# A change to a kernel

A Trainium2 kernel in raw Bass. Each change is traced through the code before it is run; then its result is given, and at the end why.

## The inputs

From the reference program:

~~~python
D_MODEL = 1024
BATCH = 1
SEQ = 256
DEPTH = 2
PLE_DIM = 256
MLA_HEADS = 8
MLA_NOPE = 64
MLA_ROPE = 32
MLA_V = 64
MLA_QK = MLA_NOPE + MLA_ROPE
MLA_Q_LORA = 384
MLA_KV_LORA = 128
ROPE_THETA = 10000.0
Q_BLOCK = 128
FNET_GROUPS = 4
GQA_Q_HEADS = 8
GQA_KV_HEADS = 2
GQA_GROUP = GQA_Q_HEADS // GQA_KV_HEADS
GQA_HEAD_DIM = 64
WINDOW = 128
WIN_BLOCK = 128
FFN_DIM = -(-8 * D_MODEL // (3 * 256)) * 256
RMS_EPS = 1e-6
IN_SPLITS = (MLA_Q_LORA, MLA_KV_LORA, MLA_ROPE,
             GQA_Q_HEADS * GQA_HEAD_DIM, GQA_KV_HEADS * GQA_HEAD_DIM, GQA_KV_HEADS * GQA_HEAD_DIM,
             D_MODEL, D_MODEL, D_MODEL)
IN_COLS = sum(IN_SPLITS)
N_HEADS = 16
HEAD_DIM = 64
ATTN_DIM = N_HEADS * HEAD_DIM
ROT_DIM = HEAD_DIM // 4
ROPE_THETA_2 = 500000.0
D_FF = 2816
FFN_RESIDUAL_WEIGHT = 0.5
N_A_LAYERS = DEPTH // 2
N_B_LAYERS = DEPTH - N_A_LAYERS
DILATION_PAIRS = ((128, 1), (512, 4), (2048, 16))
MOBA_BLOCK = 256
MOBA_TOPK = 3
MOBA_Q_CHUNK = 32
def setup_inputs(seed=0):
    out = dict(first_inputs(seed))
    for name, value in second_inputs(seed + 1).items():
        if name != "x":
            out[name + "_2"] = value
    return out
def setup_inputs(seed=0):
    import zlib
    import numpy as np
    out = dict(_drawn_inputs(seed))
    spreads = {}
    factors = {'mla_q_norm': 3.635,
     'gqa_sink': 5.743,
     'ffn1_norm_2': 8.0,
     'mix_norm_2': 8.0,
     'ffn2_norm_2': 8.0,
     'kv_norm_2': 8.0,
     'final_norm_2': 2.727}
    for name, (base, spread) in spreads.items():
        noise = np.random.default_rng([zlib.crc32(name.encode()), seed]).standard_normal(out[name].shape)
        drawn = base * np.exp(spread * noise) if base else spread * noise
        out[name] = __import__('jax').numpy.asarray(drawn.astype(out[name].dtype))
    for name, factor in factors.items():
        out[name] = (out[name] * factor).astype(out[name].dtype)
    return out
~~~

## The kernel

This version passes the check below. Parts that the changes do not touch are left out, as marked.

~~~python
import math
from contextlib import ExitStack
import numpy as np
import concourse.bass as bass
from concourse import mybir
P = 128
S = 256
T = S // P
D = 1024
DT = D // P
DEPTH = 2
PLE = 256
EPS = 1e-6
H1 = 8
NOPE, ROPE, VD = 64, 32, 64
QK = NOPE + ROPE
Q_LORA, KV_LORA = 384, 128
LORA = Q_LORA + KV_LORA
G_HD, G_KV = 64, 2
# ... lines 20 to 26 left out
Z_CUTS = (0, 512, 1024, Z_SMALL)
FFN = 2816
CH = 256
NCH = FFN // CH
H2, HD2, ROT = 16, 64, 16
THETA2 = 500000.0
WINDOWS = ((128, 1), (512, 4), (2048, 16))
SLOTS = 3
UW = 2048
BIG = 1e30
# ... lines 37 to 44 left out
U_Z, U_UQ, U_UKV, U_DFT = 0, 6, 8, 9
U_GATE_B, U_BR_B, U_GATE_A, U_BR_A, U_GATE_C, U_BR_C = 10, 14, 18, 22, 24, 28
U_OUT, U_PROJ, U_FFN, U_PGATE, UNITS1 = 30, 34, 35, 68, 72
UNITS_FFN = 3 * NCH
SPIN = "va"
def runs(*parts):
    return "".join(k * n for k, n in parts)
HALF1 = runs(("v", 6), ("a", 4), ("a", 2), ("v", 12), ("a", 4), ("v", 4), ("a", 2), ("v", 2),
# ... lines 53 to 59 stand in the diff
    0, 4, 6, 8, 10, 14, 18, 34, 36, 40, 44, 66)
TURN_FFN2 = ("v", 4 + 2 * NCH)
TURN2 = runs(TURN_FFN2, ("v", 4), ("a", 4), ("v", 4), ("a", 16), TURN_FFN2, ("v", 4),
             TURN_FFN2, ("v", 4), ("v", 4), ("a", 4), ("a", 16), TURN_FFN2)
SCORE1 = runs(("a", H1), ("v", H1))
SCORE2 = runs(("v", 2 * H2))
CLASSES = {
    "half": (HALF1, HALF2),
    "turn": (TURN1, TURN2),
    "score": (SCORE1, SCORE2),
# ... lines 70 to 72 left out
PROBS = 3
# ... lines 74 to 77 left out
PER_LAYER = dict(
    landed=32 * UNITS1 // SLOTS, hi=UNITS1, lo=UNITS1,
    half_done=len(HALF1), turn_done=len(TURN1), score_done=2 * H1, gu_done=2 * NCH, pair_done=H1,
# ... lines 81 to 83 left out
    q_ready=1, k_ready=1, kc_ready=1, shift=2 * H1, expd=H1, probs=2 * H1, alibi=H1,
# ... lines 85 to 91 left out
def unit_ends():
    used = 0
# ... lines 94 to 98 left out
    def wide(units, hf):
        return [*plain(units - 1), ("half_done", hf + 2)]
    def ffn(gu, hf):
        out = [*plain(1), ("gu_done", gu + 2)]
        for c in range(1, NCH):
            out += [*plain(1), ("gu_done", gu + 2 * c + 2), *plain(1)]
        return [*out, ("half_done", hf + 2)]
    one = []
    for c in range(3):
        one += [*plain(1), ("half_done", HF_Z + 2 * c + 2)]
    one += [("half_done", HF_UQ + 2), ("half_done", HF_UQ + 4), ("half_done", HF_UKV + 2)]
    one += [("half_done", HF_F + 3 * FGROUPS)]
    for c in range(4):
        one += [*plain(1), ("half_done", HF_GB + 2 * c + 2)]
    for units, hf in ((4, HF_GA), (2, HF_BA), (4, HF_GC), (2, HF_BC),
                      (4, HF_OUT), (1, HF_PROJ)):
        one += wide(units, hf)
# ... lines 116 to 126 stand in the diff
    def __init__(self):
        self.layer = None
        self.chunk = None
    def at(self, name, n):
        key = {"landed": "landed", "gain_in": "gain_in"}.get(name.rstrip("0123456789"), name)
        per = PER_LAYER[key]
        if self.layer is None:
            v = DEPTH * per + n
        elif n >= 0:
            v = self.layer * per + n
# ... lines 137 to 142 left out
    def read(self, cls, k):
        one, two = CLASSES[cls]
# ... lines 145 to 157 left out
def two_blocks(nc, A, out):
    ctx = ExitStack()
    with ctx:
        def sb(name, shape, dt=F32):
            return ctx.enter_context(nc.sbuf_tensor(name, shape, dt))
# ... lines 163 to 165 left out
        raw = sb("raw", [P, SLOTS, UW])
        whi = sb("whi", [P, SLOTS, UW], F32R)
        wlo = sb("wlo", [P, SLOTS, UW], F32R)
        xs = sb("xs", [P, T, D])
        h = sb("h", [P, T * D])
        act_hi = sb("act_hi", [P, DT, S], F32R)
        act_lo = sb("act_lo", [P, DT, S], F32R)
# ... lines 173 to 177 left out
        probT = sb("probT", [P, 2, T, S])
# ... lines 179 to 195 left out
        with block1:
            def b1(name, shape, dt=F32):
                return block1.enter_context(nc.sbuf_tensor(name, shape, dt))
# ... lines 199 to 218 left out
        with block2:
            def b2(name, shape, dt=F32):
                return block2.enter_context(nc.sbuf_tensor(name, shape, dt))
# ... lines 222 to 228 left out
        ps = ctx.enter_context(nc.psum_tensor("ps", [P, 8, 512], F32))
# ... lines 230 to 237 left out
        def sem(name):
            if name not in sems:
                sems[name] = ctx.enter_context(nc.semaphore(name))
            return sems[name]
# ... lines 242 to 250 left out
        def u_view(buf, u, kts, cols):
            return buf[:, u % SLOTS, 0:kts * cols].rearrange("p (k n) -> p k n", k=kts)
# ... lines 253 to 260 left out
        def _(sp):
            w = Place()
            def load(u, parts):
                sp.wait_ge(sem("lo"), w.at("lo", u - SLOTS + 1))
                assert len(parts) == 2
                for dst, src in parts:
                    sp.dma_start(dst, src).then_inc(landed[u % SLOTS], 16)
            def block(name, li, k0, kts, n0, cols):
                src = A[name][bass.ds(li, 1), k0 * P:(k0 + kts) * P, n0:n0 + cols]
                return src.rearrange("a (k p) n -> p (a k) n", p=P)
            def wide(u, name, li, k0, n0=0):
                v = u_view(raw, u, 2, D)
                load(u, [(v[:, k:k + 1, :], block(name, li, k0 + k, 1, n0, D)) for k in range(2)])
            def ffn_units(u, names, li):
# ... lines 275 to 282 left out
                def down(u, row0):
                    v = u_view(raw, u, 2, D)
                    parts = []
                    for k in range(2):
                        src = A[wd][bass.ds(li, 1), bass.ds(row0 + k * P, P), :]
# ... lines 288 to 305 left out
            sp.dma_start(xs[:, :, :], A["x"][0, :, :].rearrange("(t p) n -> p t n", p=P)).then_inc(s_in["x"], 16)
            with sp.Fori(0, DEPTH) as li:
                w.layer = li
                for c in range(3):
                    n0, cols = Z_CUTS[c], Z_CUTS[c + 1] - Z_CUTS[c]
# ... lines 311 to 313 left out
                for j in range(2):
                    cols = H1 * QK // 2
# ... lines 316 to 328 left out
                for u0, g0, br, name, tiles in ((U_GATE_A, 0, U_BR_A, "w_branch_a", 4),
# ... lines 330 to 332 left out
                    for j in range(tiles // 2):
                        wide(br + j, name, li, 2 * j)
                for j in range(4):
                    wide(U_OUT + j, "w_out", li, 2 * j)
                wide(U_PROJ, "w_ple_proj", li, 0)
                ffn_units(U_FFN, ("w_ffn_gate", "w_ffn_up", "w_ffn_down"), li)
                for j in range(4):
                    wide(U_PGATE + j, "w_ple_gate", li, 2 * j)
            w.layer = None
            u = 0
            ffn1 = ("ffn1_w_gate_2", "ffn1_w_up_2", "ffn1_w_down_2")
# ... lines 344 to 370 stand in the diff
            ffn_units(u, ffn2, 1)
            for t in range(T):
# ... lines 373 to 376 left out
        def _(pe):
            w = Place()
            def free_before(cls, k):
                _, name, n = w.read(cls, k - 2)
                pe.wait_ge(sem(name), w.at(name, n))
            def was_read(cls, k):
                _, name, n = w.read(cls, k)
                pe.wait_ge(sem(name), w.at(name, n))
            def unit_there(u):
                pe.wait_ge(sem("lo"), w.at("lo", u + 1))
            def product(outs, hi, lo, whs, wls, start, stop):
                for o, a in zip(outs, whs):
                    nc.tensor.matmul(o, hi, a, start=start, stop=False)
                for o, a in zip(outs, wls):
                    nc.tensor.matmul(o, hi, a, start=False, stop=False)
                for o, a in zip(outs, whs):
                    last = nc.tensor.matmul(o, lo, a, start=False, stop=stop)
                return last
            def turn(k, src, n, rows=P, dst=None):
                free_before("turn", k)
                bank = ps[:, 2 + k % 2, :]
# ... lines 398 to 404 left out
            def rows(k, name, n, src=None, ahead=AHEAD_TWO):
                src = ht if src is None else src
# ... lines 407 to 419 left out
            def wide_job(u, units, hf, hi, lo, ready=None, late=None):
                for j0 in range(0, units, 2):
                    for t in range(T):
                        for j in range(j0, min(j0 + 2, units)):
# ... lines 424 to 429 left out
                            vh, vl = u_view(whi, u + j, 2, D), u_view(wlo, u + j, 2, D)
                            for k in range(2):
                                kt = 2 * j + k
# ... lines 433 to 439 left out
                            if j == units - 1:
                                last.then_inc(sem("half_done"), 1)
                            elif t == T - 1:
                                last.then_inc(sem("used"), 1)
            def ffn(u, gu, tn, hf, ready):
                def gate_up(u, gu, ready=None):
                    def tile(t):
                        free_before("gu", gu + t)
                        for j in range(2):
# ... lines 449 to 458 left out
                            if t == T - 1 and j == 0:
                                last.then_inc(sem("used"), 1)
# ... lines 461 to 466 left out
                def down(u, tn, tiles=range(T), start=False, stop=False):
                    unit_there(u)
                    vh, vl = u_view(whi, u, 2, D), u_view(wlo, u, 2, D)
                    for t in tiles:
# ... lines 471 to 479 left out
                        if stop:
                            last.then_inc(sem("half_done"), 1)
                    if not stop and t == T - 1:
                        last.then_inc(sem("used"), 1)
# ... lines 484 to 505 left out
                turn_hidden(gu, tn, tiles=(1,))
                down(u + 3, tn, stop=True)
            def head(i, sc, tn, q, k, v, causal):
                rows = q[0].shape[0]
                def score():
                    free_before("score", sc)
                    for t in range(T):
                        cols = (t + 1) * P if causal else S
                        last = nc.tensor.matmul(ps[:, sc % 2, t * S:t * S + cols], q[t], k[:, 0:cols],
                                                start=True, stop=True)
                    last.then_inc(sem("score_done"), 1)
                def turn_probs():
                    free_before("turn", tn)
                    pe.wait_ge(sem("probs"), w.at("probs", sc + 1))
                    for kt in range(T):
                        for t in range(kt if causal else 0, T):
                            last = nc.tensor.transpose(ps[:, 2 + tn % 2, kt * S + t * P:kt * S + (t + 1) * P],
                                                       prob[:, sc % PROBS, t, kt * P:(kt + 1) * P], ident[:, :])
                    last.then_inc(sem("turn_done"), 1)
                def output():
                    pair, odd = sc // 2, sc % 2
                    if not odd:
                        free_before("pair", pair)
# ... lines 529 to 552 stand in the diff
                heads[0][0]()
                others[0]()
                for s in range(n):
# ... lines 556 to 564 left out
            def layer1():
                ready, turn_first = rows(TN_MIX, "h_ready", 0, ahead=AHEAD_ONE)
                turn_first(0)
                for c in range(3):
                    cols = Z_CUTS[c + 1] - Z_CUTS[c]
                    for t in range(T):
# ... lines 571 to 575 left out
                        for j in range(2):
# ... lines 577 to 579 left out
                            vh, vl = u_view(whi, u, 4, cols), u_view(wlo, u, 4, cols)
                            for k in range(4):
                                kt = 4 * j + k
# ... lines 583 to 587 left out
                            if t == T - 1 and j == 0:
                                last.then_inc(sem("used"), 1)
                        last.then_inc(sem("half_done"), 1)
                cols = H1 * QK // 2
                for j in range(2):
                    u = U_UQ + j
                    unit_there(u)
                    vh, vl = u_view(whi, u, 3, cols), u_view(wlo, u, 3, cols)
                    for t in range(T):
# ... lines 597 to 603 left out
                        last.then_inc(sem("half_done"), 1)
# ... lines 605 to 611 left out
                vh, vl = u_view(whi, U_UKV, 1, D), u_view(wlo, U_UKV, 1, D)
                for t in range(T):
# ... lines 614 to 618 left out
                    last.then_inc(sem("half_done"), 1)
                dh, dl = u_view(whi, U_DFT, 2, 3 * S), u_view(wlo, U_DFT, 2, 3 * S)
                def over_width(g):
                    for t in range(T):
# ... lines 623 to 628 left out
                        last.then_inc(sem("half_done"), 1)
# ... lines 630 to 642 left out
                    last.then_inc(sem("half_done"), 1)
                unit_there(U_DFT)
                over_width(0)
                pe.wait_ge(sem("q_ready"), w.at("q_ready", 1))
# ... lines 647 to 649 left out
                pe.wait_ge(sem("k_ready"), w.at("k_ready", 1))
# ... lines 651 to 679 left out
                            last.then_inc(sem("half_done"), 1)
                    if j == 0:
                        last.then_inc(sem("used"), 1)
# ... lines 683 to 734 left out
            def wide_here(hi, lo, ready=None):
                nonlocal u, hf
                wide_job(u, 4, hf, hi, lo, ready)
                u, hf = u + 4, hf + 2
# ... lines 739 to 748 left out
            def beside(steps, ready=None):
                def call(t, kt):
                    if ready is not None:
                        ready(t, kt)
                    if (t, kt) in steps:
                        steps[t, kt]()
                return call
            def heads_here(sc):
                nonlocal tn
                heads = []
                for i in range(H2):
                    part = slice(HD2 * (i % 2), HD2 * (i % 2 + 1))
                    heads.append(head(i, sc + i, tn + i, halves2(qT2[part, i // 2, :]), kT2[part, i // 2, :],
# ... lines 762 to 774 stand in the diff
            wide_here(act_hi, act_lo, beside({(0, 4 + e): lambda e=e: turn_q(e) for e in range(4)}))
            turn_k, last_k = head_turner("k_ready", 1, k2)
            heads = heads_here(0)
            def first_score():
# ... lines 779 to 789 stand in the diff
            ready = h_rows()
            turn_k, last_k = head_turner("k_ready", 2, k2)
# ... lines 792 to 802 stand in the diff
        def soft_of(i):
            return [soft[:, n, i % 4, :] for n in range(5)]
        @blk.scalar
        def _(act):
            w = Place()
            done = [0]
            def split(n):
                for _ in range(n):
                    u = done[0]
                    if w.layer is None and u == len(ENDS2):
                        return
                    act.wait_ge(landed[u % SLOTS], w.at(f"landed{u % SLOTS}", 32 * (u // SLOTS + 1)))
                    if not at_start:
                        name, k = w.end_of(u - SLOTS)
                        act.wait_ge(sem(name), w.at(name, k))
                    words = unit_words(u) if w.layer is not None else UW
                    nc.scalar.activation(whi[:, u % SLOTS, 0:words], raw[:, u % SLOTS, 0:words], ACT.Copy)\
                        .then_inc(sem("hi"), 1)
                    done[0] += 1
            def turned_hi(k, dst, n=4):
                act.wait_ge(sem("turn_done"), w.at("turn_done", k + 1))
                nc.scalar.activation(dst, ps[:, 2 + k % 2, 0:n * P].rearrange("p (j c) -> p j c", j=n),
                                     ACT.Copy).then_inc(sem("turn_hi"), 1)
            def turned_copy(k, dst, n=4, rows=P):
                act.wait_ge(sem("turn_done"), w.at("turn_done", k + 1))
                nc.scalar.activation(dst, ps[0:rows, 2 + k % 2, 0:n * P].rearrange("p (j c) -> p j c", j=n),
                                     ACT.Copy).then_inc(sem("turn_read_a"), 1)
# ... lines 830 to 833 left out
            def half_there(hf):
                act.wait_ge(sem("half_done"), w.at("half_done", hf + 1))
            def half_bank(hf, banks=1):
                return ps[:, 4 + 2 * (hf % 2):4 + 2 * (hf % 2) + banks, :].rearrange("p b n -> p (b n)")
# ... lines 838 to 843 left out
            def ffn(gu, tn, silu_n):
                def silu(gu, t, tn=None):
# ... lines 846 to 848 left out
                    nc.scalar.activation(hid[:, t, :], ps[:, t, 0:CH], ACT.Silu).then_inc(sem("silu"), 1)
# ... lines 850 to 878 left out
            def exps(i, scale=None, sink_h=None, causal=False):
                _, nm, sm, _, es = soft_of(i)
                if causal:
                    _, name, k = w.read("score", i)
                    act.wait_ge(sem(name), w.at(name, k))
                else:
                    act.wait_ge(sem("shift"), w.at("shift", i + 1))
                if sink_h is not None:
                    nc.scalar.activation(es, nm, ACT.Exp, bias=sink[:, sink_h:sink_h + 1])
                for t in range(T):
                    cols = (t + 1) * P if causal else S
                    src = prob[:, i % PROBS, t, 0:cols] if scale is None else ps[:, i % 2, t * S:t * S + cols]
                    last = nc.scalar.activation(prob[:, i % PROBS, t, 0:cols], src, ACT.Exp, bias=nm[:, t:t + 1],
                                                scale=scale or (-1.0 if causal else 1.0),
                                                accum_out=sm[:, t:t + 1])
                last.then_inc(sem("expd" if scale is None else "score_read_a"), 1)
            def probs_turned(sc, tn, causal):
                act.wait_ge(sem("turn_done"), w.at("turn_done", tn + 1))
                bank = ps[:, 2 + tn % 2, :].rearrange("p (k n) -> p k n", k=T)
                if causal:
                    nc.scalar.activation(probT[:, sc % 2, 0, :], bank[:, 0, :], ACT.Copy)
                    nc.scalar.activation(probT[:, sc % 2, 1, P:S], bank[:, 1, P:S], ACT.Copy)\
                        .then_inc(sem("turn_read_a"), 1)
                else:
# ... lines 903 to 909 stand in the diff
                for t in range(T):
                    act.wait_ge(sem("half_read_v"), w.at("half_read_v", HF_Z + t + 1))
# ... lines 912 to 917 left out
                cols = H1 * QK // 2
                for j in range(2):
                    for t in range(T):
                        half_there(HF_UQ + 2 * j + t)
                        nc.scalar.activation(h[:, t * 2 * cols + j * cols:t * 2 * cols + (j + 1) * cols],
                                             half_bank(HF_UQ + 2 * j + t)[:, 0:cols], ACT.Copy)\
                            .then_inc(sem("half_read_a"), 1)
# ... lines 925 to 928 left out
                for t in range(T):
# ... lines 930 to 932 left out
                    nc.scalar.activation(v1[:, t, :, :], kv[:, :, NOPE:NOPE + VD], ACT.Copy)\
                        .then_inc(sem("half_read_a"), 1)
                def width_hi(g):
                    for t in range(T):
                        hf = HF_F + 3 * g + t
                        half_there(hf)
                        nc.scalar.activation(fa_hi[:, t, :], half_bank(hf), ACT.Copy).then_inc(sem("half_hi"), 1)
# ... lines 940 to 955 left out
                def other(x):
# ... lines 957 to 965 left out
                    if x in (1, 3):
                        for t in range(T):
                            half_there(HF_GB + x - 1 + t)
                            n0 = x // 2 * (D // 2)
                            nc.scalar.activation(gate[:, t, n0:n0 + D // 2], half_bank(HF_GB + x - 1 + t),
                                                 ACT.Sigmoid).then_inc(sem("half_read_a"), 1)
# ... lines 972 to 991 left out
                            .then_inc(sem("half_read_a"), 1)
# ... lines 993 to 1005 left out
                        .then_inc(sem("half_read_a"), 1)
# ... lines 1007 to 1030 left out
                def gate_e(t):
                    half_there(HF_PG + t)
                    nc.scalar.activation(ht[:, t, :], half_bank(HF_PG + t, 2), ACT.Sigmoid)\
                        .then_inc(sem("half_read_a"), 1)
# ... lines 1035 to 1046 left out
            act.dma_start(posk[:, :], A["positions"][0:1, :].partition_broadcast(P).rearrange("p a n -> p (a n)")).then_inc(s_in["pos"], 16)
# ... lines 1048 to 1050 left out
            act.dma_start(freq[:, :], A["freq1"][0:1, :].partition_broadcast(P).rearrange("p a n -> p (a n)")).then_inc(s_in["pos"], 16)
            act.dma_start(cs2[:, :, :, :], A["trig2"][:, :, :].rearrange("c (t p) n -> p c t n", p=P)).then_inc(s_in["const"], 16)
# ... lines 1053 to 1074 left out
            def next_rows(early=0, again=False, dst=act_hi):
# ... lines 1076 to 1081 left out
                turned_rows_hi(tn, (1,), dst)
# ... lines 1083 to 1085 left out
                        square_tile(hv - T, t)
                    sq += T
            def ffn_here():
# ... lines 1089 to 1118 stand in the diff
                        pair = (s - 2) // 2
# ... lines 1120 to 1126 stand in the diff
            next_rows()
# ... lines 1128 to 1139 stand in the diff
            next_rows(again=True, dst=o2_hi)
            copy_out(k2, late=True)
            turned_rows_hi(tn, (0,))
            split(1)
            turned_rows_hi(tn, (1,))
            tn += 4
            ffn_here()
# ... lines 1147 to 1155 stand in the diff
            for t in range(T):
                square_tile(hv - T, t)
        @blk.vector
        def _(dve):
# ... lines 1160 to 1166 left out
            def split(n):
                for _ in range(n):
                    u = done[0]
                    if w.layer is None and u == len(ENDS2):
                        return
                    dve.wait_ge(sem("hi"), w.at("hi", u + 1))
                    words = unit_words(u) if w.layer is not None else UW
                    nc.vector.tensor_tensor(wlo[:, u % SLOTS, 0:words], raw[:, u % SLOTS, 0:words],
                                            whi[:, u % SLOTS, 0:words].bitcast(F32), ALU.subtract)\
                        .then_inc(sem("lo"), 1)
                    done[0] += 1
            def rest(dst, src, hi):
                return nc.vector.tensor_tensor(dst, src, hi.bitcast(F32), ALU.subtract)
# ... lines 1180 to 1194 left out
            def half_there(hf):
                dve.wait_ge(sem("half_done"), w.at("half_done", hf + 1))
            def half_bank(hf, banks=1):
                return ps[:, 4 + 2 * (hf % 2):4 + 2 * (hf % 2) + banks, :].rearrange("p b n -> p (b n)")
# ... lines 1199 to 1204 left out
            def ffn(gu, tn):
                def times_up(gu, t):
                    dve.wait_ge(sem("silu"), w.at("silu", gu + t + 1))
                    nc.vector.tensor_tensor(hid[:, t, :], hid[:, t, :], ps[:, t, CH:2 * CH], ALU.mult)\
                        .then_inc(sem("gu_read_v"), 1)
                def hidden_lo(tn, tiles=range(T)):
                    for t in tiles:
                        at = (slice(None), slice(None), slice(t * P, (t + 1) * P))
                        turned_lo(tn + t, hid_lo[at], hid_hi[at], CH // P)
                def chunk(gu, tn):
                    times_up(gu, 0)
                    hidden_lo(tn)
                    split(1)
                    times_up(gu, 1)
                    split(2)
                times_up(gu, 0)
                split(1)
                times_up(gu, 1)
                split(1)
                chunk(gu + 2, tn)
                with dve.Fori(0, NCH - 3) as i:
                    w.chunk = i
                    chunk(gu + 4, tn + 2)
                w.chunk = None
                done[0] += 3 * (NCH - 4)
                hi_n[0] += T * (NCH - 4)
                gu, tn = gu + 2 * (NCH - 1), tn + 2 * (NCH - 1)
                hidden_lo(tn - T)
                times_up(gu, 0)
                hidden_lo(tn, (0,))
                split(1)
                times_up(gu, 1)
                split(1)
                hidden_lo(tn, (1,))
            def shifts(i, add=None, scale=1.0, sink_h=None, causal=False):
# ... lines 1240 to 1249 left out
                if sink_h is None:
                    for t in range(T):
                        cols = (t + 1) * P if causal else S
# ... lines 1253 to 1258 left out
                for t in range(T):
                    cols = (t + 1) * P if causal else S
# ... lines 1261 to 1269 left out
            def normalise(i, ready, with_sink=False, causal=False):
# ... lines 1271 to 1275 left out
                for t in range(T):
                    cols = (t + 1) * P if causal else S
                    last = nc.vector.tensor_scalar(prob[:, i % PROBS, t, 0:cols], prob[:, i % PROBS, t, 0:cols],
                                                   rs[:, t:t + 1], None, ALU.mult)
# ... lines 1280 to 1286 stand in the diff
                dve.wait_ge(sem(name), w.at(name, k))
                nc.vector.tensor_tensor(xs[:, t, :], xs[:, t, :], ht[:, t, :], ALU.add)\
# ... lines 1289 to 1292 left out
            def layer1():
                nonlocal half_hi
                half_hi = 0
                turned_rows_lo(TN_MIX, 1)
                def z_half(c, t):
                    hf = HF_Z + 2 * c + t
                    n0, cols = Z_CUTS[c], Z_CUTS[c + 1] - Z_CUTS[c]
# ... lines 1300 to 1367 left out
                        dve.wait_ge(sem("lo"), w.at("lo", done[0]))
# ... lines 1369 to 1497 left out
            def add_and_norm(scale=None, lo=act_lo, hi=act_hi):
# ... lines 1499 to 1502 left out
                turned_rows_lo(tn, 0, lo, hi)
# ... lines 1504 to 1506 left out
                turned_rows_lo(tn, 1, lo, hi)
                n, tn, hf = n + T, tn + 4, hf + T
            def ffn_here():
# ... lines 1510 to 1522 stand in the diff
                    head_turns[sc + i] = tn + i
                for s in range(H2 + 3):
                    if s < H2:
                        shifts(sc + s, add=mask, scale=float(HD2) ** -0.5, causal=True)
# ... lines 1527 to 1548 stand in the diff
            for t in range(T):
                norm_tile(t)
            split(3)
# ... lines 1552 to 1555 left out
            n, tn = n + T, tn + 4
            ffn_here()
# ... lines 1558 to 1568 stand in the diff
                add_tile(t, 0.5)
                scaled(n + t, n // 2, ht[:, t, :], xs[:, t, :]).then_inc(sem("result"), 1)
        @blk.gpsimd
        def _(pool):
# ... lines 1573 to 1589 left out
            def rotate(src, dst, c, s, n_heads, half, ready):
                tiles = src[0].shape[1]
# ... lines 1592 to 1608 left out
            def layer1(li):
# ... lines 1610 to 1612 left out
                pool.wait_ge(sem("pair_done"), w.at("pair_done", 0))
# ... lines 1614 to 1624 left out
                pool.wait_ge(sem("half_read_a"), w.at("half_read_a", 4))
                halves = (hq[:, :, :, NOPE:NOPE + r], hq[:, :, :, NOPE + r:QK])
                rotate(halves, halves, cs1[:, 0], cs1[:, 1], H1, r, "q_ready")
                pool.wait_ge(sem("q_ready"), w.at("q_ready", 1))
# ... lines 1629 to 1631 left out
                pool.wait_ge(sem("k_ready"), w.at("k_ready", 1))
                for i in range(H1):
# ... lines 1634 to 1638 left out
                    if i == 1:
                        for u in (U_GATE_B, U_GATE_B + 1):
                            pool.wait_ge(sem("lo"), w.at("lo", u))
                            pool.wait_ge(sem("hi"), w.at("hi", u + 1))
                            nc.gpsimd.tensor_tensor(wlo[:, u % SLOTS, :], raw[:, u % SLOTS, :],
                                                    whi[:, u % SLOTS, :].bitcast(F32), ALU.subtract)\
                                .then_inc(sem("lo"), 1)
                pool.wait_ge(sem("pair_done"), w.at("pair_done", H1))
# ... lines 1647 to 1694 left out
            for which in range(2):
# ... lines 1696 to 1699 left out
                src = angle
                for part in (part1, part2, part3):
                    table(nc.gpsimd.tensor_scalar(whole, turns_, -part, None, ALU.mult))
                    table(nc.gpsimd.tensor_tensor(near, whole, src, ALU.add))
                    src = near
# ... lines 1705 to 1738 left out
            def rotate_heads(buf, ready, after, n_ready):
                v = buf[:, :, :].rearrange("p t (h c) -> p t h c", h=H2)
                for t in range(T):
                    one = slice(t, t + 1)
                    pool.wait_ge(sem("half_read_a"), w.at("half_read_a", after - T + t + 1))
                    halves = (v[:, one, :, 0:ROT // 2], v[:, one, :, ROT // 2:ROT])
                    rotate(halves, halves, cs2[:, 0, one], cs2[:, 1, one], H2, ROT // 2, ready)
                    pool.wait_ge(sem(ready), w.at(ready, T * (n_ready - 1) + t + 1))
# ... lines 1747 to 1754 left out
            rotate_heads(q2, "q_ready", 2, 1)
            rotate_heads(k2, "k_ready", 4, 1)
            norm_here()
# ... lines 1758 to 1766 stand in the diff
    i = np.arange(S)
    angle = 2 * np.pi * (np.outer(i, i) % S) / S
    c, s = np.cos(angle) / 16.0, np.sin(angle) / 16.0
    dft = np.concatenate([c, -s, s], axis=1).astype(np.float32)
    half = ROPE // 2
    freq1 = (np.float32(THETA1) ** (-np.arange(half, dtype=np.float32) / np.float32(half)))
    freq1 = freq1.astype(np.float32).reshape(1, half)
    half = ROT // 2
    freq2 = (np.float32(THETA2) ** (-np.arange(half, dtype=np.float32) / np.float32(half))).astype(np.float32)
# ... lines 1776 to 1781 left out
    first = np.where(count > 0, np.log(np.maximum(count, 1)) * HD2 ** 0.5, -BIG)
# ... lines 1783 to 1817 left out
~~~

## The check

Each version is built for the chip and then run in the instruction-level simulator with its race detector on. The run must end, and the outputs must be finite and agree with the reference within bounds. A version can fail by a data race, a semaphore race, a deadlock, NaN or inf, wrong values, a read of memory that it has not written, or a refusal by the build. The simulator fills memory that was never written with NaN and refuses most reads of bytes that still belong to an earlier tile.

## Change 1, to the kernel above

~~~diff
--- before.py
+++ after.py
@@ -53,7 +53,7 @@
              ("a", 2), ("v", 2), ("v", 2), ("a", 2), ("v", 2), ("a", 2))
 HF_Z, HF_UQ, HF_UKV, HF_F, HF_GB, HF_BB, HF_GA, HF_BA, HF_GC, HF_BC, HF_OUT, HF_PROJ, HF_DOWN, HF_PG = (
     0, 6, 10, 12, 24, 28, 32, 34, 36, 38, 40, 42, 44, 46)
-HALF2 = runs(("v", 2), ("a", 6), ("v", 2), ("v", 2), ("a", 2), ("v", 2), ("a", 4), ("v", 2), ("v", 2))
+HALF2 = runs(("v", 2), ("a", 8), ("v", 2), ("v", 2), ("a", 2), ("v", 2), ("a", 6), ("v", 2), ("v", 2))
 TURN1 = runs(("v", 4), ("v", 2), ("a", 2), ("v", 2), ("a", 4), ("v", 4), ("a", 16), ("v", 2),
              ("v", 4), ("v", 4), ("v", 2 * NCH), ("v", 4))
 TN_MIX, TN_C, TN_QC, TN_KC, TN_Q, TN_K, TN_HEAD, TN_P, TN_MERGE, TN_FFN, TN_HID, TN_PLE = (
@@ -116,11 +116,11 @@
     one += ffn(0, HF_DOWN) + wide(4, HF_PG)
     assert len(one) == UNITS1
     per_layer, used = used, 0
-    two = ffn(0, 0)
-    for n in range(4):
-        two += wide(4, 2 + 2 * n)
-    two += ffn(2 * NCH, 10) + wide(4, 12) + ffn(4 * NCH, 14)
-    two += wide(4, 16) + wide(4, 18) + wide(4, 20) + ffn(6 * NCH, 22)
+    def values(hf):
+        return [*wide(2, hf), *wide(2, hf + 2)]
+    two = ffn(0, 0) + wide(4, 2) + wide(4, 4) + values(6) + wide(4, 10)
+    two += ffn(2 * NCH, 12) + wide(4, 14) + ffn(4 * NCH, 16)
+    two += wide(4, 18) + values(20) + wide(4, 24) + ffn(6 * NCH, 26)
     return one, two, per_layer
 ENDS1, ENDS2, PER_LAYER["used"] = unit_ends()
 class Place:
@@ -344,27 +344,34 @@
             ffn2 = ("ffn2_w_gate_2", "ffn2_w_up_2", "ffn2_w_down_2")
             ffn_units(u, ffn1, 0)
             u += UNITS_FFN
-            for n in range(3):
+            for n in range(2):
                 for j in range(4):
                     wide(u + j, "a_w_qkv_2", 0, 2 * j, n * D)
                 u += 4
+            for i in range(4):
+                v = u_view(raw, u + i, 4, D // 2)
+                load(u + i, [(v[:, k:k + 2, :], block("a_w_qkv_2", 0, 4 * (i % 2) + k, 2,
+                                                     2 * D + i // 2 * (D // 2), D // 2)) for k in (0, 2)])
+            u += 4
             for j in range(4):
                 wide(u + j, "a_w_o_2", 0, 2 * j)
             u += 4
             ffn_units(u, ffn2, 0)
             u += UNITS_FFN
-            def shared(u, n):
-                for j in range(4):
-                    v = u_view(raw, u + j, 2, D)
-                    load(u + j, [(v[:, k, :], A["kv_w_2"][(2 * j + k) * P:(2 * j + k + 1) * P, n * D:(n + 1) * D])
-                                 for k in range(2)])
-            shared(u, 0)
+            def shared(k0, kts, n0, cols):
+                return A["kv_w_2"][k0 * P:(k0 + kts) * P, n0:n0 + cols].rearrange("(k p) n -> p k n", p=P)
+            for j in range(4):
+                v = u_view(raw, u + j, 2, D)
+                load(u + j, [(v[:, k:k + 1, :], shared(2 * j + k, 1, 0, D)) for k in range(2)])
             u += 4
             ffn_units(u, ffn1, 1)
             u += UNITS_FFN
             for j in range(4):
                 wide(u + j, "b_w_q_2", 0, 2 * j)
-            shared(u + 4, 1)
+            for i in range(4):
+                v = u_view(raw, u + 4 + i, 4, D // 2)
+                load(u + 4 + i, [(v[:, k:k + 2, :], shared(4 * (i % 2) + k, 2, D + i // 2 * (D // 2), D // 2))
+                                 for k in (0, 2)])
             for j in range(4):
                 wide(u + 8 + j, "b_w_o_2", 0, 2 * j)
             u += 12
@@ -529,24 +536,38 @@
                     was_read("turn", tn)
                     o = ps[VD * odd:VD * (odd + 1), 5 + 2 * (pair % 2), :]
                     for kt in range(T):
-                        c0 = kt * P if causal else 0
-                        last = nc.tensor.matmul(o[:, c0:S], v[:, kt], probT[:, sc % 2, kt, c0:S],
+                        last = nc.tensor.matmul(o, v[:, kt], probT[:, sc % 2, kt, :],
                                                 start=kt == 0, stop=kt == T - 1)
                     if odd:
                         last.then_inc(sem("pair_done"), 1)
-                return score, turn_probs, output
-            def attend(heads, scored, values):
+                def causal_output():
+                    pair, odd = sc // 2, sc % 2
+                    if not odd and pair % (H2 // 2):
+                        was_read("pair", pair - 1)
+                    was_read("turn", tn)
+                    for t in range(T):
+                        o = ps[VD * odd:VD * (odd + 1), t, P:2 * P]
+                        for kt in range(t + 1):
+                            last = nc.tensor.matmul(o, v[:, kt], probT[:, sc % 2, kt, t * P:(t + 1) * P],
+                                                    start=kt == 0, stop=kt == t)
+                    if odd:
+                        last.then_inc(sem("pair_done"), 1)
+                return score, turn_probs, causal_output if causal else output
+            def attend(heads, values, others):
                 n = len(heads)
                 for s in range(n):
-                    for i in (s, s + 1) if s == 0 else (s + 1,):
-                        if scored <= i < n:
-                            heads[i][0]()
+                    if 1 <= s < n - 1:
+                        heads[s + 1][0]()
                     if s == 2:
-                        was_read("half", values)
+                        was_read("half", values + T - 1)
+                    if s == 2 + n // 2:
+                        was_read("half", values + 2 * T - 1)
                     if s >= 2:
                         heads[s - 2][2]()
                     if s >= 1:
                         heads[s - 1][1]()
+                    if s in others:
+                        others[s]()
             def attend_beside(heads, others):
                 n = len(heads)
                 assert len(others) == n
@@ -762,13 +783,62 @@
                                       v2[:, :, i * HD2:(i + 1) * HD2], True))
                 tn += H2
                 return heads
-            def output_job(heads, pair):
-                def last_turn():
-                    heads[-2][2]()
-                    heads[-1][1]()
-                wide_here(o2_hi, o2_lo, beside({
-                    (0, 0): lambda: was_read("pair", pair - 1), (0, 1): last_turn, (0, 2): heads[-1][2],
-                    (1, 0): lambda: was_read("pair", pair)}))
+            def value_block(c, j, t, hi, lo, steps=None):
+                unit, half = u + 2 * c + j, hf + 2 * c + t
+                if t == 0:
+                    unit_there(unit)
+                if j == 0:
+                    free_before("half", half)
+                vh, vl = u_view(whi, unit, 4, D // 2), u_view(wlo, unit, 4, D // 2)
+                for k in range(4):
+                    kt = 4 * j + k
+                    if steps and (j, t, k) in steps:
+                        steps[j, t, k]()
+                    last = product([ps[:, 4 + 2 * t, :]], hi[:, kt, t * P:(t + 1) * P], lo[:, kt, t * P:(t + 1) * P],
+                                   [vh[:, k, :]], [vl[:, k, :]], kt == 0, kt == DT - 1)
+                if j == 1:
+                    last.then_inc(sem("half_done"), 1)
+                elif t == T - 1:
+                    last.then_inc(sem("used"), 1)
+            def output_block(p, pair, tiles=range(T)):
+                unit, k = u + p // 2, p % 2
+                if 0 in tiles:
+                    was_read("pair", pair + p)
+                    if k == 0:
+                        unit_there(unit)
+                vh, vl = u_view(whi, unit, 2, D), u_view(wlo, unit, 2, D)
+                for t in tiles:
+                    if p == 0:
+                        free_before("half", hf + t)
+                    last = product([ps[:, 4 + 2 * t + n, :] for n in range(2)],
+                                   o2_hi[:, p, t * P:(t + 1) * P], o2_lo[:, p, t * P:(t + 1) * P],
+                                   [vh[:, k, n * 512:(n + 1) * 512] for n in range(2)],
+                                   [vl[:, k, n * 512:(n + 1) * 512] for n in range(2)], p == 0, p == DT - 1)
+                    if p == DT - 1:
+                        last.then_inc(sem("half_done"), 1)
+                    elif (k, t) == (1, T - 1):
+                        last.then_inc(sem("used"), 1)
+            def mix(heads, pair, hi, lo, steps):
+                nonlocal u, hf
+                for j in range(2):
+                    for t in range(T):
+                        value_block(0, j, t, hi, lo, steps)
+                values, uv, uo, ho = hf, u, u + 4, hf + 2 * T
+                def value_late(j, t):
+                    nonlocal u, hf
+                    u, hf = uv, values
+                    value_block(1, j, t, hi, lo)
+                    u, hf = uo, ho
+                others = {2 * j + t: lambda j=j, t=t: value_late(j, t) for j in range(2) for t in range(T)}
+                others.update({2 * p + 5: lambda p=p: output_block(p, pair) for p in range(H2 // 2 - 2)})
+                attend(heads, values, others)
+                heads[-2][2]()
+                heads[-1][1]()
+                output_block(H2 // 2 - 2, pair, (0,))
+                heads[-1][2]()
+                output_block(H2 // 2 - 2, pair, (1,))
+                output_block(H2 // 2 - 1, pair)
+                u, hf = uo + 4, ho + T
             ffn_here()
             wide_here(act_hi, act_lo, h_rows())
             turn_q, last_q = head_turner("q_ready", 1, q2)
@@ -779,11 +849,12 @@
                 for k in (last_q - 1, last_q, last_k - 1, last_k):
                     was_read("turn", k)
                 heads[0][0]()
-            steps = {(0, 4 + e): lambda e=e: turn_k(e) for e in range(4)}
-            steps.update({(1, 5): first_score, (1, 6): heads[1][0]})
-            wide_here(act_hi, act_lo, beside(steps))
-            attend(heads, 2, hf - 1)
-            output_job(heads, H2 // 2 - 1)
+            def beside_values(turner):
+                steps = {(0, 0, 1 + e): lambda e=e: turner(e) for e in range(2)}
+                steps.update({(1, 0, 2 + e): lambda e=e: turner(2 + e) for e in range(2)})
+                steps.update({(1, 1, 1): first_score, (1, 1, 3): heads[1][0]})
+                return steps
+            mix(heads, 0, act_hi, act_lo, beside_values(turn_k))
             ffn_here()
             wide_here(o2_hi, o2_lo, h_rows())
             ffn_here()
@@ -792,11 +863,7 @@
             wide_here(act_hi, act_lo, beside({(1, 4 + e): lambda e=e: turn_k(e) for e in range(4)}, ready))
             turn_q, last_q = head_turner("q_ready", 2, q2)
             heads = heads_here(H2)
-            steps = {(0, 4 + e): lambda e=e: turn_q(e) for e in range(4)}
-            steps.update({(1, 5): first_score, (1, 6): heads[1][0]})
-            wide_here(o2_hi, o2_lo, beside(steps))
-            attend(heads, 2, hf - 1)
-            output_job(heads, H2 - 1)
+            mix(heads, H2 // 2, o2_hi, o2_lo, beside_values(turn_q))
             ffn_here()
         def stat_of(w, n):
             return n % PER_LAYER["squared"] if w.layer is not None else n
@@ -903,7 +970,10 @@
                     nc.scalar.activation(probT[:, sc % 2, :, :], bank, ACT.Copy).then_inc(sem("turn_read_a"), 1)
             def pair_hi(pair, dst):
                 act.wait_ge(sem("pair_done"), w.at("pair_done", pair + 1))
-                nc.scalar.activation(dst, ps[:, 5 + 2 * (pair % 2), 0:S], ACT.Copy).then_inc(sem("pair_hi"), 1)
+                src = ps[:, 5 + 2 * (pair % 2), 0:S]
+                if w.layer is None:
+                    src, dst = ps[:, 0:T, P:2 * P], dst.rearrange("p (t n) -> p t n", t=T)
+                nc.scalar.activation(dst, src, ACT.Copy).then_inc(sem("pair_hi"), 1)
             def layer1():
                 turned_rows_hi(TN_MIX, (1,))
                 split(1)
@@ -1089,30 +1159,38 @@
                 nonlocal tn, hf, gu, hv
                 ffn(gu, tn, 0)
                 tn, hf, gu, hv = tn + 2 * NCH, hf + T, gu + 2 * NCH, hv + T
-            def copy_out(dst, early=None, between=None, late=False):
+            def copy_out(dst, early=None, late=False):
                 nonlocal hf
                 split(1)
                 if early is not None:
                     early()
                 split(1)
                 for t in range(T):
-                    if t == 1 and between is not None:
-                        between()
                     half_there(hf + t)
                     nc.scalar.activation(dst[:, t, :], half_bank(hf + t, 2), ACT.Copy)\
                         .then_inc(sem("half_read_a"), 1)
-                    if between is None and (t == 0 or not late):
+                    if t == 0 or not late:
                         split(1)
                 hf += T
-            def turn_queries():
+            def copy_values(c, t):
+                half_there(hf + 2 * c + t)
+                nc.scalar.activation(v2[:, t, c * 512:(c + 1) * 512], half_bank(hf + 2 * c + t), ACT.Copy)\
+                    .then_inc(sem("half_read_a"), 1)
+            def turn_queries(between=0):
                 nonlocal tn
                 for t in range(T):
                     for g in range(2):
                         turned_copy(tn + 2 * t + g, qT2[:, 4 * g:4 * g + 4, t * P:(t + 1) * P])
+                    if t == 0:
+                        split(between)
                 tn += 4
-            def attend(sc, first=0):
-                nonlocal tn
-                for s in range(first, H2 + 2):
+            def attend(sc):
+                nonlocal tn, hf
+                copy_values(0, 0)
+                exps(sc, causal=True)
+                copy_values(0, 1)
+                split(1)
+                for s in range(1, H2 + 2):
                     if s < H2:
                         exps(sc + s, causal=True)
                     if s >= 2 and s % 2:
@@ -1120,7 +1198,12 @@
                         pair_hi((sc // 2) + pair, o2_hi[:, pair, :])
                     if 1 <= s <= H2:
                         probs_turned(sc + s - 1, tn + s - 1, True)
+                    if s in (3, 4):
+                        copy_values(1, s - 3)
+                    if s in (2, 5, 8, 12):
+                        split(1)
                 tn += H2
+                hf += 2 * T
             turned_rows_hi(tn, (1,))
             tn += 4
             ffn_here()
@@ -1128,12 +1211,8 @@
             copy_out(q2)
             copy_out(k2, early=turn_queries)
             tn += 4
-            def first_head(sc):
-                exps(sc, causal=True)
-                split(1)
-            copy_out(v2, between=lambda: first_head(0))
-            attend(0, 1)
-            split(3)
+            split(1)
+            attend(0)
             hf, hv = hf + T, hv + T
             next_rows(early=1)
             ffn_here()
@@ -1147,9 +1226,8 @@
             next_rows()
             tn += 4
             copy_out(q2)
-            copy_out(v2, early=turn_queries, between=lambda: first_head(H2))
-            attend(H2, 1)
-            split(3)
+            turn_queries(between=1)
+            attend(H2)
             hf, hv = hf + T, hv + T
             next_rows(early=1)
             ffn_here()
@@ -1280,7 +1358,11 @@
                 last.then_inc(sem("probs"), 1)
             def pair_lo(pair, dst, hi):
                 dve.wait_ge(sem("pair_hi"), w.at("pair_hi", pair + 1))
-                rest(dst, ps[:, 5 + 2 * (pair % 2), 0:S], hi).then_inc(sem("pair_read_v"), 1)
+                src = ps[:, 5 + 2 * (pair % 2), 0:S]
+                if w.layer is None:
+                    src = ps[:, 0:T, P:2 * P]
+                    dst, hi = (x.rearrange("p (t n) -> p t n", t=T) for x in (dst, hi))
+                rest(dst, src, hi).then_inc(sem("pair_read_v"), 1)
             def residual(n, g, hf, t):
                 scaled(n, g, ht[:, t, :], half_bank(hf, 2)).then_inc(sem("half_read_v"), 1)
                 _, name, k = w.read("half", hf)
@@ -1510,13 +1592,15 @@
                 nonlocal tn, gu
                 ffn(gu, tn)
                 tn, gu = tn + 2 * NCH, gu + 2 * NCH
-            def turn_keys():
+            def turn_keys(between=0):
                 nonlocal tn
                 for t in range(T):
                     for g in range(2):
                         turned_copy(tn + 2 * t + g, kT2[:, 4 * g:4 * g + 4, t * P:(t + 1) * P])
+                    if t == 0:
+                        split(between)
                 tn += 4
-            def attend(sc, mask_n, early=0):
+            def attend(sc, mask_n):
                 nonlocal tn
                 dve.wait_ge(s_in["mask"], 16 * mask_n)
                 for i in range(H2):
@@ -1527,22 +1611,20 @@
                     if s >= 4 and s % 2 == 0:
                         pair = (s - 3) // 2
                         pair_lo(sc // 2 + pair, o2_lo[:, pair, :], o2_hi[:, pair, :])
-                    if s == 0:
-                        split(early)
                     if 1 <= s <= H2:
                         normalise(sc + s - 1, ("expd", sc + s), causal=True)
+                    if s in (1, 3, 5, 8, 12):
+                        split(1)
                 tn += H2
             turned_rows_lo(tn, 1)
             tn += 4
             ffn_here()
             add_and_norm(0.5)
-            split(9)
-            hf += 3 * T
+            split(8)
+            hf += 4 * T
             tn += 4
-            turn_keys()
-            split(1)
-            attend(0, 1, early=1)
-            split(3)
+            turn_keys(between=1)
+            attend(0, 1)
             add_and_norm()
             ffn_here()
             add_and_norm(0.5, o2_lo, o2_hi)
@@ -1558,11 +1640,10 @@
             add_and_norm(0.5)
             split(2)
             turn_keys()
-            split(4)
-            hf += 2 * T
+            split(3)
+            hf += 3 * T
             tn += 4
-            attend(H2, 2, early=1)
-            split(3)
+            attend(H2, 2)
             add_and_norm()
             ffn_here()
             for t in range(T):
@@ -1758,9 +1839,9 @@
             load_mask(1)
             norm_here()
             norm_here()
-            rotate_heads(k2, "k_ready", 8, 2)
+            rotate_heads(k2, "k_ready", 10, 2)
             norm_here()
-            rotate_heads(q2, "q_ready", 10, 2)
+            rotate_heads(q2, "q_ready", 12, 2)
             norm_here()
             norm_here()
 def host_constants():
~~~

### Trace

1. Hunks in order.
   - HALF2: 24 entries become 28.
   - `unit_ends`: `values(hf)` added, and later `hf` bases shifted.
   - SP loads: V weights now come as four units of 4 k-tiles x 512 columns.
   - PE `head`: causal output moves from banks 5/7 to banks 0 and 1, columns 128:256.
   - PE `attend`: gains `others`.
   - `output_job` is replaced by `value_block`, `output_block` and `mix` on banks 4..7.
   - ACT: `pair_hi` source, `copy_out`, `copy_values`, `turn_queries`, `attend` and split places change.
   - DVE: `pair_lo` source, `turn_keys`, split places and `hf` steps change.
   - Pool: `rotate_heads` thresholds go 8 to 10 and 10 to 12.

2. Half numbering. The jobs are ffn 0, q 2, k 4, values 6..9, out 10, ffn 12, shared K 14, ffn 16, q 18, values 20..23, out 24, ffn 26. HALF2 reads v2, a8, v2, v2, a2, v2, a6, v2, v2, which is 28 entries and matches job by job. The ACT reads before the second K number 8, so 10 after it and 12 after q agree with `rotate_heads`. Values start at even 6 and 20, so `ps[:, 4 + 2 * t, :]` equals `half_bank(hf)` for both tiles. The numbering holds.

3. Weight units. Load `i` carries k-tiles 4*(i%2).. and columns `i // 2 * (D // 2)`. `value_block` uses unit `u + 2*c + j`, kt = 4*j+k, which is the same placement. Its end events are `used` at j=0, t=1 and `half_done` at j=1. `wide(2, hf)` expects one `used`, then `half_done` hf+2. In `output_block`, k=1, t=1 gives `used` for three units and p=7 gives `half_done`, which agrees with `wide(4, ...)`.

4. Can the splits deadlock? Take v0..v2 as ready when the value job starts, as three slots and four splits per wide job give.
   - ACT then splits v3 (needs v0 released at block (0,1)) and o0 (needs v1, values+2).
   - ACT splits o1 at s=2 (v2, released on PE at s=1), o2 at s=5 (v3, PE s=3), and o3 at s=8 (o0, released by p=1 on PE at s=7).
   - ACT splits the next unit at s=12 (o1, released by p=3 on PE at s=11).
   - PE s=7 needs pair 1 read, which DVE does at s=6 before its split at 8. PE s=11 needs pair 3, read by DVE at s=10.
   - DVE totals: old 9+1+1+3 = 14, new 8+1+5 = 14. Second attention: 3 before plus 5 inside, against 4+1+3.
   No cycle appears.

5. Do pair waits close on themselves? PE at s=4 issues score 5, then output 2, which waits for pair 0. DVE reaches `pair_lo(0)` at s=4 after `shifts(4)`; score 4 was issued at PE s=3. ACT does `pair_hi(0)` at s=3 after output 1, also at PE s=3. Progress is possible.

6. The second mix feeds `o2_hi, o2_lo` to the value product while `pair_hi` overwrites `o2_hi`. Late blocks j=0 read kt 0..3 at s=0,1. Blocks j=1 read kt 4..7 at s=2,3. Pair 0 is written after output 1 raises `pair_done` at PE s=3, after every kt 0..3 read; the Trainium skill says matmuls complete in program order. Pair 4 comes at ACT s=11. There is no byte overlap here.

7. Values before use. `was_read("half", values + T - 1)` at s=2 covers columns 0:512, heads 0..7. At s=10 `values + 2*T - 1` covers heads 8..15, whose first output is at s=10. `values` is taken as `hf` before the late blocks, so 6+1 and 6+3 are right. This closes.

8. Output bytes in banks 0 and 1. A causal score writes bank sc%2, columns 0:128 (t=0) and 256:512 (t=1). The output uses 128:256, so the bytes are disjoint. For t=1, kt=0 starts and kt=1 adds back to back, with no other start between them in that bank; t=0 has one product. The odd head writes partitions 64..127, different quadrants from the even head. The PSUM page's rule that a start clears a whole bank x quadrant therefore harms no open sum.

9. Does anything order those outputs with score reads of the same bank? At PE s=3: score 4 goes into bank 0 after `free_before("score", 4)`, which covers only the read of score 2. Then `heads[1][2]()` writes banks 0 and 1. Its wait is `was_read("turn", tn)` for head 1; `was_read("pair", ...)` is skipped for an odd head. DVE, the reader of all SCORE2 entries, may start `shifts(4)` on bank 0 once score 4 is done, while PE writes head 1's t=0 block into bank 0, partitions 64..127. The shift read covers all partitions, those quadrants included. Neither side waits for the other.

10. A second pair of accesses, with its lines fully printed. ACT `pair_hi(0)` reads `ps[:, 0:T, P:2 * P]`, both banks, after `pair_done` from PE s=3. PE at s=4 issues score 5 into bank 1 after only `free_before("score", 5)`, the DVE read of score 3. The wait on pair 0 comes afterwards, inside output 2. Thus a PE write and an ACT read of bank 1 are unordered. The same holds for `pair_lo(0)` by DVE. Mid loop, s=9: head 7's output precedes `pair_hi(3)`, and score 11 at s=10 goes to bank 1 with only the read of score 9 awaited.

11. Was that spacing present before? Outputs lay in 5/7 and scores in 0/1, so these pairs never shared a bank. The Trainium skill's PSUM page states that two engines on one bank x quadrant at once collide even on disjoint columns, and that ordering must go by bank x quadrant.

12. Remaining places: the next ffn writes banks 0/1 only after `output_block` waited for all pairs. The three-dimensional views in `pair_hi` and `pair_lo` are 2 x 128 on each side and step partitions through dim 0. Both close.

13. Counts, bytes and values agree throughout. What remains is the sharing of banks 0 and 1 between output products or pair reads and the scores, ordered by no wait and recurring for most heads. The forecast is a PSUM bank conflict; the main doubt is whether disjoint columns are let through by the check.

Verdict before the run: it fails with a data race (chance of passing: 40 in 100).

### Result

The version was refused by the build.

~~~text
AssertionError: matmul output free dimension mismatch: expected 256 (rhs free dimension), but got 512
  line 741, in _: layer1()
  line 714, in layer1: attend_beside(heads, others)
  line 580, in attend_beside: heads[s - 1][2]()
  line 539, in output: last = nc.tensor.matmul(o, v[:, kt], probT[:, sc % 2, kt, :],
~~~

## Trying a fix

The message says that a matmul's `rhs` has 256 free elements while its output has 512. The call comes from `layer1` through `attend_beside`, so `head` returned the non-causal `output`. There `o` is `ps[VD * odd:VD * (odd + 1), 5 + 2 * (pair % 2), :]`, a whole bank of 512 fp32 columns, and `probT[:, sc % 2, kt, :]` has S = 256. The old call cut the output with `o[:, c0:S]`, where `c0` was 0 without causality. The change dropped `c0` from both operands and the bound `S` with it. A repair has to give the output 256 columns, starting at 0, because `pair_hi` and `pair_lo` read `0:S` in layer 1. Restoring the slice at the matmul does that. The new `causal_output` already cuts both operands to P columns, so it lacks this slip.

~~~diff
--- before.py
+++ after.py
@@ -537,5 +537,5 @@
                     o = ps[VD * odd:VD * (odd + 1), 5 + 2 * (pair % 2), :]
                     for kt in range(T):
-                        last = nc.tensor.matmul(o, v[:, kt], probT[:, sc % 2, kt, :],
+                        last = nc.tensor.matmul(o[:, 0:S], v[:, kt], probT[:, sc % 2, kt, :],
                                                 start=kt == 0, stop=kt == T - 1)
                     if odd:
~~~

Output and `rhs` both have 256 columns, and layer 1 again writes exactly what its pair readers take, so the refusal should go. The patch adds no wait or count. The build stopped before the second block, so its unit and half numbering is untested. The larger risk is step 10: scores and pair reads share banks 0 and 1 at disjoint columns without a wait. A check by bytes lets that through, a check by bank does not. Chance of passing: 66 in 100.

The patched version failed with a data race.

~~~text
PsumBankConflict: PSUM bank conflict (core 0): PE WRITE(ps) and the earlier DVE READ(ps) both use PSUM bank 0, partitions 0-31, and nothing orders them: the earlier instruction is DVE instruction #775 and engine PE is only synchronized with DVE instructions through #770. Two engines may not access one 2048-byte PSUM bank within the same 32-partition quadrant at the same time, reads included and whether or not their bytes overlap (here partitions 0-127 on DVE and 0-63 on PE): the bank is one single-ported RAM per partition and the hardware does not arbitrate. On trn2 the NEFF runs to completion and NRT reports TRAINIUM_NC_ERROR_TYPE_PSUM_COLLISION (NRT_EXEC_COMPLETED_WITH_ERR, code 1004), a colliding read can return corrupted data and a colliding Activation or DVE write is mostly dropped; measured for every pairing of a PE write, an Activation read or write and a DVE read or write in one block, clean across quadrants and across banks. Order the two with a semaphore wait, or put them on different banks. (neuron-cc's scheduler fences such pairs, in a pass concourse does not run; Tile se
~~~

### A second try, on top of the first

The width fault is gone; it hid the bank sharing that steps 9 and 10 of the trace found. The message, cut at its end, names a PE write and DVE read #775 of bank 0; PE knows DVE only through #770. `causal_output` writes banks 0 and 1 while DVE may read the score issued just before. `pair_hi` and `pair_lo` read both banks while the next score is written. Each output must await the read of the score issued before it, head `sc + 3`, and each odd score from the sixth on the read of the pair finished before it. With the scores in banks 0 and 1 and the turns in banks 2 and 3, no bank is free beside `output_block`, so this try adds waits. They would deadlock at s = 5: DVE's split awaits ACT's, behind `pair_hi(1)`, behind output 3. DVE splits at 5, 8 and 12 therefore move one step later.

~~~diff
--- before.py
+++ after.py
@@ -517,4 +517,6 @@
                 def score():
                     free_before("score", sc)
+                    if causal and sc % 2 and sc % H2 >= 5:
+                        was_read("pair", (sc - 5) // 2)
                     for t in range(T):
                         cols = (t + 1) * P if causal else S
@@ -543,4 +545,5 @@
                 def causal_output():
                     pair, odd = sc // 2, sc % 2
+                    was_read("score", min(sc + 3, sc // H2 * H2 + H2 - 1))
                     if not odd and pair % (H2 // 2):
                         was_read("pair", pair - 1)
@@ -1614,5 +1617,5 @@
                     if 1 <= s <= H2:
                         normalise(sc + s - 1, ("expd", sc + s), causal=True)
-                    if s in (1, 3, 5, 8, 12):
+                    if s in (1, 3, 6, 9, 13):
                         split(1)
                 tn += H2
~~~

Scores, outputs and pair reads now alternate on banks 0 and 1, ACT against DVE included, since no score follows a finished pair before its read. DVE needs only ACT's earlier step at each split, and PE's units o1 and o2 still come before s = 9 and 13, with five splits as before. The new risks are a wait cycle through left-out lines of `shifts`, or a further conflict in the second block that the first one hid. Chance of passing: 77 in 100.

The patched version passed the check.

The runs confirm the width cure, and that waits on score and pair reads with later splits pass together; the patched version was not run on a chip. The patch cures the bank fault. That a score counts as read only after DVE's last PSUM read of it rests on left-out lines of `shifts`. The patch gives up the overlap of outputs with score reads and of scores with pair reads. "head `sc + 3`" fails for heads 13 to 15 of each attention: `min` picks its last head, 15. No run tested the moved splits alone.

## Why change 1 failed

Outside DoubleRow mode, the builder requires a matmul output's free size to equal that of the right operand; the rule is the message's. Before the change `o[:, c0:S]`, with `c0` 0 for a non-causal head, kept it.

The first run showed a second fault. By the Trainium skill's PSUM page, a bank is guarded by bank and quadrant of 32 partitions: no two engines may access one at the same time, reads included, even at disjoint columns. Before the change causal outputs lay in banks 5 and 7 and scores in banks 0 and 1, so no output or pair read met a score. `free_before("score", sc)` awaits only the score two places back, which was enough while a bank held nothing but scores.

On a chip. The build refuses this version, so no program exists and nothing reaches a chip.

The trace in hindsight. Step 1 reduced the `head` hunk to "causal output moves from banks 5/7 to banks 0 and 1", and step 8 then checked only `causal_output`. No step visited the edited call in `output`, though the returned `causal_output if causal else output` shows that non-causal heads still run it. Step 13's "Counts, bytes and values agree throughout" was therefore false.

Steps 9 to 11 named the second fault, and the run of the first try bore out step 9: a PE write and a DVE read of bank 0 with no order between them. The reported write covers partitions 0 to 63, so it is an even head's output and not that of step 9's head 1. The pair reads of step 10 got no message of their own. Step 13's doubt whether disjoint columns are let through is settled: they are not. The verdict named a real fault, but the refusal by the build comes before any race. No run shows step 4's split places wrong for the change as it stood; the second try, by its own reasoning, moved three of them because of its added waits.

To carry over. When a closure is split into two variants and the slice moves out of the matmul call, compare the output's free size with the moving operand's in both variants, including the one meant to stay as it was. When a product moves into a PSUM bank that another engine reads, order the two by bank and 32-partition quadrant, then trace the splits again with the new waits.
